# A change to a kernel

A Trainium2 kernel in Tile for eight cores. Each change is traced through the code before it is run; then its result is given, and at the end why.

## The inputs

From the reference program:

~~~python
D_MODEL = 1024
BATCH = 1
SEQ = 256
DEPTH = 2
N_HEADS = 8
HEAD_DIM = 64
QK_WIDTH = 2 * N_HEADS * HEAD_DIM
V_WIDTH = N_HEADS * 2 * HEAD_DIM
Q_BLOCK = 128
ATTN_SCALE = HEAD_DIM ** -0.5
CONV_WIDTH = 31
D_FF = 3584
N_EXPERTS = 8
TOP_K = 2
PLE_DIM = 256
N_EVEN = (DEPTH + 1) // 2
N_ODD = DEPTH // 2
NORM_EPS = 1e-6
LN_EPS = 1e-5
kernel_name = 'hybrid_diffattn_conformer_moe_ple'
~~~

The reference program's inputs, by name, type and shape, before any split over the cores:

~~~text
x: bfloat16 [1, 256, 1024]
p: bfloat16 [2, 1, 256, 256]
mix_norm_g: bfloat16 [2, 1024]
ffn_norm_g: bfloat16 [2, 1024]
attn_w_qkv: bfloat16 [1, 1024, 3072]
attn_w_o: bfloat16 [1, 1024, 1024]
attn_g_q: bfloat16 [1, 2, 64]
attn_g_k: bfloat16 [1, 2, 64]
attn_lam_q1: bfloat16 [1, 64]
attn_lam_k1: bfloat16 [1, 64]
attn_lam_q2: bfloat16 [1, 64]
attn_lam_k2: bfloat16 [1, 64]
attn_g_sub: bfloat16 [1, 128]
conv_w_pw1: bfloat16 [1, 1024, 2048]
conv_b_pw1: bfloat16 [1, 2048]
conv_w_dw: bfloat16 [1, 31, 1024]
conv_b_dw: bfloat16 [1, 1024]
conv_ln_g: bfloat16 [1, 1024]
conv_ln_b: bfloat16 [1, 1024]
conv_w_pw2: bfloat16 [1, 1024, 1024]
conv_b_pw2: bfloat16 [1, 1024]
ffn_w_gate: bfloat16 [1, 1024, 3584]
ffn_w_up: bfloat16 [1, 1024, 3584]
ffn_w_down: bfloat16 [1, 3584, 1024]
moe_w_router: bfloat16 [1, 1024, 8]
moe_b_router: bfloat16 [1, 8]
moe_w_gate: bfloat16 [1, 8, 1024, 3584]
moe_w_up: bfloat16 [1, 8, 1024, 3584]
moe_w_down: bfloat16 [1, 8, 3584, 1024]
ple_w_proj: bfloat16 [2, 256, 1024]
ple_norm_g: bfloat16 [2, 1024]
ple_gate_norm_g: bfloat16 [2, 1024]
ple_w_gate: bfloat16 [2, 1024, 1024]
~~~

## The kernel

This version passes the check below. Parts that the changes do not touch are left out, as marked.

~~~python
from concourse import mybir
import concourse.bass as bass
from concourse import dve_ops
C8 = ("core_a", "core_b", "hbm")
BF = mybir.dt.bfloat16
HF = mybir.dt.float16
I32 = mybir.dt.int32
U32 = mybir.dt.uint32
F32 = mybir.dt.float32
AF = mybir.ActivationFunctionType
OP = mybir.AluOpType
AX = mybir.AxisListType
GROUPS = [list(range(8))]
def input_shard_spec():
    return {
        "p": (None, None, C8, None),
        "conv_w_dw": (None, None, C8),
        "conv_b_dw": (None, C8),
        "attn_w_o": (None, C8, None),
        "ffn_w_gate": (None, None, C8),
        "ffn_w_up": (None, None, C8),
        "ffn_w_down": (None, C8, None),
# ... lines 23 to 26 left out
def kernel(tc, ins, outs):
    nc = tc.nc
    V, A, P, T, S = nc.vector, nc.scalar, nc.gpsimd, nc.tensor, nc.sync
    def dep(inst, on):
        tc.add_manual_dep(
            inst.ins, on.ins.name,
            mybir.DependencyInfo(mybir.DependencyClass.Sync, mybir.DependencyReason.DATA),
            reason="load after send",
        )
    with tc.sbuf_pool(name="sb", bufs=1) as sb, tc.sbuf_pool(name="wk", bufs=1) as wk, \
            tc.sbuf_pool(name="wk2", bufs=2) as wk2, \
            tc.psum_pool(name="ps", bufs=4) as psp, tc.psum_pool(name="yb", bufs=1) as ybp:
        def ps(shape, dt=F32):
            return psp.tile(shape, dt, name="ps", tag="ps")
        YB = [ybp.tile([128, 512], F32, name=f"yb{i}") for i in range(4)]
        pid = S.partition_id()
        mask = sb.tile([128, 256], BF, name="mask")
        V.memset(mask[:], 0.0)
        ident = sb.tile([128, 128], BF, name="ident")
# ... lines 46 to 50 left out
        def warm(n, rhs, bank=3, on=None):
            w = rhs.free_size()
            for _ in range(n):
                mm = T.matmul(YB[bank][:, 0:w], lhsT=ident[:], rhs=rhs, start=True, stop=True)
                if on is not None:
                    dep(mm, on)
        for _ in range(28):
            T.matmul(YB[3][:, 0:128], lhsT=mask[:, 0:128], rhs=mask[:, 0:128], start=True, stop=True)
        early = wk.tile([128, 6144], BF, name="early", tag="early")
# ... lines 60 to 63 left out
        vec = sb.tile([20, 128], BF, name="vec")
        row = sb.tile([1, 6, 128], BF, name="row")
        A.preload_act_table_set("natural_log_exp_and_others")
        S.dma_start(out=x_all[:, 0, :], in_=xs_[:, 0, :])
        V.memset(vec[:], 0.0)
        A.dma_start(out=vec[0:8, :], in_=ins["mix_norm_g"][0:1, :].rearrange("l (c p) -> (l c) p", p=128))
        S.dma_start(out=x_all[:, 1, :], in_=xs_[:, 1, :])
# ... lines 71 to 77 left out
        ln8 = sb.tile([8, 2, 128], BF, name="ln8")
        p_own = sb.tile([32, 2, 256], BF, name="p_own")
        dw_in = sb.tile([31, 128], BF, name="dw_in")
        wr = wk.tile([8, 1024], BF, name="wr", tag="gath")
        br = sb.tile([1, 8], BF, name="br")
        wo = wk2.tile([128, 1024], BF, name="wo", tag="xs")
        x0 = sb.tile([128, 256], BF, name="x0")
        gate_dep = [None]
        def load(out, in_):
            i = S.dma_start(out=out, in_=in_)
            if gate_dep[0] is not None:
                dep(i, gate_dep[0])
        NB = 4
        NV = 6
        W = []
        for i in range(NB):
            wgu_ = sb.tile([128, 8, 896], BF, name=f"wgu{i}")
            wd_ = sb.tile([128, 4, 1024], BF, name=f"wd{i}")
            V.memset(wd_[64:128, 3, :], 0.0)
            W.append((wgu_[:], wd_[:]))
        def load_ff(w, g, u, d, parts="gud"):
            wgu, wd = w
# ... lines 100 to 115 left out
        SQ = [sb.tile([128, 8192], BF, name=f"sq{i}") for i in range(2)]
        wd4 = sb.tile([128, 4, 1024], BF, name="wd4")
        V.memset(wd4[64:128, 3, :], 0.0)
        SQV = [t[:].rearrange("p (k c) -> p k c", k=8) for t in SQ]
        def load_sq(src, i, q0=0, q1=4):
            sr = src.rearrange("(k p) c -> p k c", p=128)
            for q in range(q0, q1):
                load(SQV[i][:, q * 2:q * 2 + 2, :], sr[:, q * 2:q * 2 + 2, :])
        SQE = [t[:, 0:7168].rearrange("p (k f) -> p k f", k=8) for t in SQ]
        ew = [W[1], W[2], W[3], W[0], (SQE[0], wd4[:]), (SQE[1], W[1][1]), (W[1][0], W[2][1]), (W[2][0], W[3][1])]
        def load_e(e, parts="gud"):
            load_ff(ew[e], ins["moe_w_gate"][0, e], ins["moe_w_up"][0, e], ins["moe_w_down"][0, e], parts)
# ... lines 128 to 131 left out
        S.dma_start(out=wo[:], in_=ins["attn_w_o"][0])
        P.dma_start(out=vec[9:10, :], in_=ins["conv_b_dw"][:, :])
        S.dma_start(out=vec[10:12, :],
                    in_=ins["conv_b_pw1"][0].rearrange("(two c) -> two c", two=2)[:, bass.ds(pid * 128, 128)])
# ... lines 136 to 154 left out
        idh = sb.tile([128, 128], HF, name="idh")
        V.tensor_copy(out=idh[:], in_=ident[:])
        idf = sb.tile([128, 128], F32, name="idf")
        V.tensor_copy(out=idf[:], in_=ident[:])
        onesf = sb.tile([1, 128], F32, name="onesf")
        V.memset(onesf[:], 1.0)
        onesb = sb.tile([1, 128], BF, name="onesb")
        V.memset(onesb[:], 1.0)
        inv128 = sb.tile([128, 1], BF, name="inv128")
        V.memset(inv128[:], 1.0 / 128)
        eps6 = sb.tile([128, 1], F32, name="eps6")
        V.memset(eps6[:], 1e-6)
        mhalf = sb.tile([128, 4], F32, name="mhalf")
        V.memset(mhalf[:], -0.5)
        def blocks(n, w, nm):
            t = sb.tile([n, 128], BF, name=nm)
            P.memset(t[:], 1.0)
            P.affine_select(out=t[:], in_=t[:], compare_op=OP.is_ge, fill=0.0, base=0, pattern=[[1, 128]],
                            channel_multiplier=-w)
            P.affine_select(out=t[:], in_=t[:], compare_op=OP.is_ge, fill=0.0, base=w - 1, pattern=[[-1, 128]],
                            channel_multiplier=w)
            return t
        iota = sb.tile([128, 513], HF, name="iota")
        P.iota(iota[:], pattern=[[1, 513]], base=0, channel_multiplier=0, allow_small_or_imprecise_dtypes=True)
        tri = sb.tile([128, 128], BF, name="tri")
# ... lines 180 to 182 left out
        ones = sb.tile([128, 128], BF, name="ones")
# ... lines 184 to 186 left out
        e32 = sb.tile([128, 32], F32, name="e32")
        V.tensor_reduce(out=e32[:], in_=idf[:].rearrange("p (j t) -> p t j", j=4), axis=AX.X, op=OP.add)
        m4 = sb.tile([128, 4, 32], F32, name="m4")
        V.tensor_scalar(out=m4[:], in0=e32[:].unsqueeze(1).to_broadcast([128, 4, 32]), scalar1=1.0 / 1024, scalar2=None, op0=OP.mult)
        e16 = sb.tile([128, 16], F32, name="e16")
        V.tensor_reduce(out=e16[:], in_=idf[:].rearrange("p (r t) -> p t r", r=8), axis=AX.X, op=OP.add)
        m8 = sb.tile([128, 8, 16], F32, name="m8")
        V.tensor_scalar(out=m8[:], in0=e16[:].unsqueeze(1).to_broadcast([128, 8, 16]), scalar1=1.0 / 1024, scalar2=None, op0=OP.mult)
        def sel(val, nm):
            t = sb.tile([128, 2, 32], BF, name=nm)
            V.memset(t[:], 0.0)
            for h in range(2):
                V.tensor_scalar(out=t[:, h, h * 16:(h + 1) * 16], in0=e16[:], scalar1=val, scalar2=None, op0=OP.mult)
            return t
# ... lines 201 to 203 left out
        def rsqrt(out, in_):
            n, m = in_.shape
            return P.tensor_tensor(out=out, in0=in_, in1=mhalf[0:n, 0:m], op=OP.pow)
# ... lines 207 to 209 left out
        vt = sb.tile([128, 20], F32, name="vt")
        V.tensor_copy(out=vt[:, 0:8], in_=vps_[:, 0:8])
        hT = wk2.tile([128, 8, 256], HF, name="hT", tag="xs")
# ... lines 213 to 221 left out
        ss = wk.tile([128, 2], F32, name="ss")
        junk = wk.tile([128, 1024], BF, name="junk", tag="ysrc")
        for b in range(2):
            A.activation(out=junk[:], in_=x_all[:, b, :], func=AF.Square, accum_out=ss[:, b:b + 1])
        rs = wk.tile([128, 2], F32, name="rs")
        V.tensor_scalar(out=rs[:], in0=ss[:], scalar1=1.0 / 1024, scalar2=1e-6, op0=OP.mult, op1=OP.add)
        ems = wk.tile([128, 2], F32, name="ems")
        V.tensor_scalar(out=ems[:], in0=rs[:], scalar1=1e-6, scalar2=None, op0=OP.mult)
        def lnexp(out, in_, **kw):
            A.activation(out=out, in_=in_, func=AF.Ln, **kw)
            last_exp[0] = A.activation(out=out, in_=out, func=AF.Exp, scale=-0.5)
        last_exp = [None]
        rs2 = wk.tile([128, 2], F32, name="rs2")
        lnexp(rs2[:], rs[:])
        gq1 = wk.tile([1, 128], F32, name="gq1")
# ... lines 237 to 239 left out
        gqk = wk.tile([128, 128], F32, name="gqk", tag="fb")
        gqk_op = V.tensor_copy(out=gqk[:], in_=gqp[:])
        qkT = sb.tile([128, 2, 256], HF, name="qkT")
        vv = sb.tile([128, 2, 128], HF, name="vv")
        qps = []
        for b in range(2):
            qp = ps([128, 256])
            for k in range(8):
                T.matmul(qp[:], lhsT=hT[:, k, b * 128:(b + 1) * 128], rhs=wqkv[:, k, 0:256], start=(k == 0), stop=(k == 7))
            qps.append(qp)
        vps2 = ps([128, 2, 128])
        for b in range(2):
# ... lines 252 to 254 left out
        wproj_ = wk.tile([128, 6144], BF, name="wproj", tag="early")
# ... lines 256 to 258 left out
        lp = wk.tile([1, 2, 64], F32, name="lp")
        lp_op = V.tensor_tensor(out=lp[:], in0=row[:, 2:6:2, 0:64], in1=row[:, 3:6:2, 0:64], op=OP.mult)
        dep(lp_op, gqk_op)
        ls = wk.tile([1, 2], F32, name="ls")
        V.tensor_reduce(out=ls[:], in_=lp[:], axis=AX.X, op=OP.add)
        le = wk.tile([1, 2], F32, name="le")
        A.activation(out=le[:], in_=ls[:], func=AF.Exp)
        nl = wk.tile([1, 1], F32, name="nl")
        V.tensor_tensor(out=nl[:], in0=le[:, 1:2], in1=le[:, 0:1], op=OP.subtract)
        V.tensor_scalar(out=nl[:], in0=nl[:], scalar1=-0.2, scalar2=None, op0=OP.add)
        nlam = sb.tile([128, 1], F32, name="nlam")
# ... lines 270 to 273 left out
        for b in range(2):
            sq = wk2.tile([128, 256], F32, name="sqqk", tag="sl")
            A.activation(out=sq[:], in_=qps[b][:, 0:256], func=AF.Square)
            s4 = wk2.tile([128, 4], F32, name="s4")
            V.tensor_reduce(out=s4[:], in_=sq[:].rearrange("p (c d) -> p c d", c=4), axis=AX.X, op=OP.add)
            r4 = wk2.tile([128, 4], F32, name="r4")
            lnexp(r4[:], s4[:], scale=1.0 / 64, bias=ems[:, b:b + 1])
            r4s.append(r4)
        for b in range(2):
            qp, r4 = qps[b], r4s[b]
            qn = wk2.tile([128, 4, 64], HF, name="qn")
# ... lines 285 to 299 left out
        aT = sb.tile([128, 2, 256], HF, name="aT")
        sps, rls, pes = [], [], []
        for b in range(2):
            n = 128 * (b + 1)
            sp = [YB[2 * b + c][:, 0:256] for c in range(2)]
            for c in range(2):
                T.matmul(sp[c][:, 0:n], lhsT=qkT[c * 64:(c + 1) * 64, 0, b * 128:(b + 1) * 128],
                         rhs=qkT[c * 64:(c + 1) * 64, 1, 0:n], start=True, stop=False)
                T.matmul(sp[c][:, 0:n], lhsT=ident[:], rhs=mask[:, 256 - n:256], start=False, stop=True)
            sps.append(sp)
        wps = ps([128, 256])
        for _ in range(12):
            T.matmul(wps[:], lhsT=ident[:], rhs=qkT[:, 0, :], start=True, stop=True)
        for b in range(2):
            n = 128 * (b + 1)
            nm = wk2.tile([128, 2], F32, name="nm")
            l2 = wk2.tile([128, 2], F32, name="l2")
            pe = wk2.tile([128, 2, 256], F32, name="pe", tag="act")
            for c in range(2):
                V.tensor_reduce(out=nm[:, c:c + 1], in_=sps[b][c][:, 0:n], axis=AX.X, op=OP.max, negate=True)
                A.activation(out=pe[:, c, 0:n], in_=sps[b][c][:, 0:n], func=AF.Exp, bias=nm[:, c:c + 1],
                             accum_out=l2[:, c:c + 1])
            rls.append(l2)
            pes.append(pe)
        for b in range(2):
            n = 128 * (b + 1)
            pe = pes[b]
            rl = wk2.tile([128, 2], F32, name="rl")
# ... lines 328 to 330 left out
            at = wk2.tile([128, 256], HF, name="at")
# ... lines 332 to 342 left out
        gs8 = sb.tile([128, 1], F32, name="gs8")
# ... lines 344 to 347 left out
        wrf = sb.tile([128, 8, 8], F32, name="wrf")
        V.tensor_tensor(out=wrf[:], in0=wrp[:].rearrange("p e k -> p k e"),
                        in1=vt[:, 12:20].unsqueeze(2).to_broadcast([128, 8, 8]), op=OP.mult)
        oT = sb.tile([128, 256], HF, name="oT")
        osq = sb.tile([128, 256], BF, name="osq")
# ... lines 353 to 363 left out
        ro = wk.tile([128, 2], F32, name="ro")
        lnexp(ro[:], osp[:], bias=eps6[:, 0:1])
        last_trigger = [None]
        def alltoall(dst, src):
            with tc.collective(replica_groups=GROUPS, shared_outs=[dst[:]], sems=1) as cc:
                inc = cc.remote_dma_broadcast_einops(dst[:], src[:], remote_sem=cc.sems[0],
                                                     rearrange="R (S t) h d -> S (R t) h d")
                cc.wait_inc(cc.sems[0], inc, acquire=[dst[:]])
        def alltoall2(dst, dsts, srcs):
            with tc.collective(replica_groups=GROUPS, shared_outs=[dst[:]], sems=2) as cc:
                incs = []
                for i in range(2):
                    incs.append(cc.remote_dma_broadcast_einops(dsts[i], srcs[i], remote_sem=cc.sems[i],
                                                               rearrange="R (S t) d -> S (R t) d"))
                for i in range(2):
                    cc.wait_inc(cc.sems[i], incs[i], acquire=[dsts[i]])
        def allgather(dst, src, tile):
            with tc.collective(replica_groups=GROUPS, shared_outs=[tile[:]], sems=1) as cc:
                inc = cc.remote_dma_broadcast_einops(dst, src, remote_sem=cc.sems[0],
                                                     repeat="R (a t) d -> S (R t) a d", sizes={"a": 8})
                last_trigger[0] = cc.last_trigger
                cc.wait_inc(cc.sems[0], inc, acquire=[tile[:]])
        def reduce_q(ydst, s):
            xp = ps([128, 256])
            for j in range(4):
                for h in range(2):
                    T.matmul(xp[32 * j:32 * j + 32, :], lhsT=s[:, h, :], rhs=ydst[:, h, j * 256:(j + 1) * 256],
                             start=(h == 0), stop=(h == 1), tile_position=(0, 32 * j))
            return xp
        ysrc = wk.tile([128, 2, 1024], HF, name="ysrc", tag="ysrc")
# ... lines 394 to 404 left out
        ydst = wk.tile([128, 2, 1024], HF, name="ydst", tag="ydst")
        alltoall(ydst, ysrc)
        load_sq(ins["ple_w_gate"][0], 0, 1, 2)
        gq = sb.tile([128, 8, 256], BF, name="gq")
# ... lines 409 to 414 left out
        lnq = sb.tile([128, 2, 128], BF, name="lnq")
        A.copy(out=lnq[:], in_=lnp_[:])
        ehs = sb.tile([128, 2, 256], F32, name="ehs")
        es = sb.tile([128, 2], F32, name="es")
        def ple_e():
            pTs = []
            for i in range(2):
# ... lines 422 to 424 left out
                pT = wk2.tile([128, 2, 32], BF, name="pT")
                V.tensor_copy(out=pT[:], in_=pp[:])
                pTs.append(pT)
            warm(3, x1b[0][:, 0:256])
            for i in range(2):
# ... lines 430 to 438 left out
                jk = wk.tile([128, 256], BF, name="sqe")
                last_e[0] = A.activation(out=jk[:], in_=ehs[:, i, :], func=AF.Square, accum_out=es[:, i:i + 1])
        x1b, last_e = [None], [None]
        dwT = sb.tile([128, 31], F32, name="dwT")
        bgh = sb.tile([128, 1], F32, name="bgh")
        unat = sb.tile([128, 30 + 256], HF, name="unat")
# ... lines 445 to 451 left out
        x1 = wk.tile([128, 256], F32, name="x1", tag="xa")
        gate_dep[0] = V.tensor_tensor(out=x1[:], in0=xp[:], in1=x0[:], op=OP.add)
        last_pow = [None]
        def token_rstd(x, out=None, fill=4):
            j_ = wk.tile([128, 256], BF, name="sqj")
            s1 = wk.tile([128, 1], F32, name="s1")
# ... lines 458 to 461 left out
            if out is None:
                out = wk.tile([128, 1], F32, name="r2")[:]
            r1 = wk.tile([128, 1], F32, name="r1")
# ... lines 465 to 467 left out
        def ple_norm():
            mp = ps([128, 2])
            T.matmul(mp[:], lhsT=m4[:].rearrange("p j t -> p (j t)"), rhs=es[:], start=True, stop=True)
            r1 = wk.tile([128, 2], F32, name="re1")
            V.tensor_scalar(out=r1[:], in0=mp[:], scalar1=1e-6, scalar2=4.0, op0=OP.add, op1=OP.mult)
            r2 = wk.tile([128, 2], F32, name="re2")
            rsqrt(r2[:], r1[:])
            for i in range(2):
                V.scalar_tensor_tensor(out=ehs[:, i, :], in0=ehs[:, i, :], scalar=r2[:, i:i + 1], in1=gq[:, PLE0 + i, :],
                                       op0=OP.mult, op1=OP.mult)
        def gained(x, g, scale=1.0 / 64, h=None):
            if h is None:
                h = wk.tile([128, 256], HF, name="hq")
            V.scalar_tensor_tensor(out=h[:], in0=x[:], scalar=scale, in1=gq[:, g, :], op0=OP.mult, op1=OP.mult)
            return h
        def send_normed(x, g, fill=4):
            msg = gained(x, g)
            rr = token_rstd(x, fill=fill)
            ha_ = wk.tile([128, 8, 256], HF, name="ha", tag="gath")
            ra_ = wk.tile([128, 2, 1], F32, name="ra")
            with tc.collective(replica_groups=GROUPS, shared_outs=[ha_[:], ra_[:]], sems=2) as cc:
                inc = cc.remote_dma_broadcast_einops(ha_[:], msg[:], remote_sem=cc.sems[0],
                                                     repeat="R (a t) d -> S (R t) a d", sizes={"a": 8})
                inc2 = cc.remote_dma_broadcast_einops(ra_[:], rr[0:32, :], remote_sem=cc.sems[1],
                                                      repeat="R (h t) d -> S (R t) h d", sizes={"h": 2})
                last_trigger[0] = cc.last_trigger
                gate_dep[0] = last_pow[0]
                cc.wait_inc(cc.sems[0], inc, acquire=[ha_[:]])
                cc.wait_inc(cc.sems[1], inc2, acquire=[ra_[:]])
            return (ha_, ra_), msg
        def gather_T(got):
            ha_, ra_ = got
            src = ha_[:].rearrange("p (j h) d -> p j h d", j=4)
            dgs = wk.tile([128, 2, 128], HF, name="dgs")
            for h in range(2):
                V.tensor_scalar(out=dgs[:, h, :], in0=idh[:], scalar1=ra_[:, h, :], scalar2=None, op0=OP.mult)
            hT = wk2.tile([128, 8, 256], HF, name="hT", tag="xs")
# ... lines 505 to 523 left out
        diag_ = wk.tile([128, 6144], BF, name="diag", tag="early")
# ... lines 525 to 531 left out
        FC = ((0, 128), (128, 128), (256, 128), (384, 64))
        def conv_diags(k0, k1, on):
            for k in range(k0, k1):
                if k % 2 == 0:
                    dep(V.tensor_scalar(out=diag[:, k, :], in0=ident[:], scalar1=dwT[:, k:k + 1], scalar2=None, op0=OP.mult), on)
                else:
                    dep(P.tensor_scalar(out=diag[:, k, :], in0=ident[:], scalar1=dwT[:, k:k + 1], scalar2=None, op0=OP.mult), t2)
        def ffn(w, hT):
            wgu, wd = w
            act = wk2.tile([128, 4, 256], HF, name="act")
            def mm(out, c0):
                for k in range(8):
                    T.matmul(out, lhsT=wgu[:, k, c0:c0 + 128], rhs=hT[:, k, :], start=(k == 0), stop=(k == 7))
            def silu(c, fn, g):
                sl = wk2.tile([128, 256], F32, name="sl")
                A.activation(out=sl[0:fn, :], in_=g, func=AF.Silu)
                return sl
            def mul(c, p, sl, up):
                return V.scalar_tensor_tensor(out=act[p:p + 64, c, :], in0=sl[p:p + 64, :], scalar=1.0 / 16, in1=up,
                                              op0=OP.mult, op1=OP.mult)
            prev = ps([128, 256])
            mm(prev[:], 384)
            sl3 = wk.tile([128, 256], F32, name="sl3", tag="fb")
# ... lines 555 to 573 left out
        def reduce_scatter(yp, dt, s, between=None):
            ysrc = wk.tile([128, 2, 1024], dt, name="ysrc", tag="ysrc")
            ydst = wk.tile([128, 2, 1024], dt, name="ydst", tag="ydst")
# ... lines 577 to 594 left out
        x2 = wk.tile([128, 256], F32, name="x2", tag="xb")
        gate_dep[0] = V.tensor_tensor(out=x2[:], in0=xp[:], in1=x1[:], op=OP.add)
        def q_matmul(xT, w):
            zp = ps([128, 256])
            for k in range(8):
                for j in range(4):
                    T.matmul(zp[32 * j:32 * j + 32, :], lhsT=xT[:, k, :], rhs=w[:, k, j * 256:(j + 1) * 256],
                             start=(k == 0), stop=(k == 7), tile_position=(0, 32 * j))
            return zp
        def q_T(h, dt, idn):
            tp = ps([128, 2, 128], dt)
            for b in range(2):
                T.transpose(tp[:, b, :], h[:, b * 128:(b + 1) * 128], idn[:])
            xT = wk.tile([128, 4, 2, 32], dt, name="xT" + str(dt)[-4:])
            V.tensor_copy(out=xT[:].rearrange("p j b t -> p b j t"), in_=tp[:].rearrange("p b (j t) -> p b j t", j=4))
            return xT[:].rearrange("p j b t -> p (j b) t")
        def ple(i, x, w, eh, name, tag, dt=F32):
            xT = q_T(gained(x, GATE0 + i, 1.0 / 128), HF, idh)
            r = token_rstd(x, fill=2)
            zp = q_matmul(xT, w)
            if i == 0:
                warm(12, w[:, 0, 0:256])
            z = wk.tile([128, 256], F32, name="z", tag="fa")
            A.activation(out=z[:], in_=zp[:], func=AF.Tanh, scale=r)
            y = wk.tile([128, 256], F32, name=name, tag=tag)
            V.scalar_tensor_tensor(out=y[:], in0=z[:], scalar=1.0, in1=eh, op0=OP.add, op1=OP.mult)
            y2 = y if dt is F32 else wk.tile([128, 256], dt, name="y2")
            V.tensor_tensor(out=y2[:], in0=y[:], in1=x[:], op=OP.add)
            return y2
# ... lines 624 to 634 left out
        tg = wk.tile([128, 256], F32, name="tg", tag="fa")
        A.activation(out=tg[:], in_=gp1[:], func=AF.Tanh, scale=0.5, bias=bgh[:, 0:1])
        tg1 = wk.tile([128, 256], F32, name="tg1", tag="fb")
# ... lines 638 to 643 left out
        acc = wk.tile([128, 256], F32, name="acc", tag="fa")
# ... lines 645 to 651 left out
        cT = sb.tile([128, 2, 128], HF, name="cT")
# ... lines 653 to 655 left out
        c_src = sb.tile([128, 2, 128], HF, name="c_src")
        c_dst = sb.tile([128, 2, 128], HF, name="c_dst")
# ... lines 658 to 665 left out
        st = wk.tile([128, 2, 2], F32, name="st")
        V.tensor_reduce(out=st[:, 0, :], in_=c_dst[:], axis=AX.X, op=OP.add)
        cj = wk.tile([128, 128], BF, name="cj")
# ... lines 669 to 673 left out
        ln = sb.tile([128, 4, 2], F32, name="ln")
# ... lines 675 to 678 left out
        un = wk.tile([128, 2, 128], F32, name="un", tag="fa")
        sw = wk.tile([128, 2, 128], HF, name="sw")
# ... lines 681 to 693 left out
        swT = wk.tile([128, 8, 2, 16], HF, name="swT")
        V.tensor_copy(out=swT[:].rearrange("p r h t -> p h r t"), in_=swp[:].rearrange("p h (r t) -> p h r t", r=8))
        x3b = wk.tile([128, 256], F32, name="x3b", tag="fb")
# ... lines 697 to 699 left out
        x4 = wk.tile([128, 256], F32, name="x4", tag="xb")
        V.tensor_tensor(out=x4[:], in0=x4p[:], in1=x3b[:], op=OP.add)
        h4m = sb.tile([128, 264], BF, name="h4m")
# ... lines 703 to 705 left out
        brb = sb.tile([32, 8], F32, name="brb")
# ... lines 707 to 713 left out
        rhalf = sb.tile([32, 1], F32, name="rhalf")
        V.tensor_scalar(out=rhalf[:], in0=r4t[0:32, :], scalar1=1.0 / 128, scalar2=None, op0=OP.mult)
        V.tensor_scalar(out=h4m[:, 0:256], in0=h4b[:], scalar1=r4t, scalar2=None, op0=OP.mult)
        lg = sb.tile([32, 8], F32, name="lg")
        lg_op = V.scalar_tensor_tensor(out=lg[:], in0=rp[:], scalar=rhalf[:, 0:1], in1=brb[:], op0=OP.mult, op1=OP.add)
        mx = sb.tile([32, 8], F32, name="mx")
        V.max(out=mx[:], in_=lg[:])
        nm12 = sb.tile([32, 1], F32, name="nm12")
        V.tensor_reduce(out=nm12[:], in_=mx[:, 0:2], axis=AX.X, op=OP.add, negate=True)
        ixu = sb.tile([32, 8], U32, name="ixu")
        V.max_index(out=ixu[:], in_max=mx[:], in_values=lg[:])
        tg2 = sb.tile([32, 8], F32, name="tg2")
        A.activation(out=tg2[:], in_=lg[:], func=AF.Tanh, scale=2.0, bias=nm12[:, 0:1])
        ixf = sb.tile([32, 2], F32, name="ixf")
        V.tensor_copy(out=ixf[:], in_=ixu[:, 0:2])
        g1 = sb.tile([32, 8], F32, name="g1")
        V.tensor_scalar(out=g1[:], in0=iota[0:32, 0:8], scalar1=ixf[:, 0:1], scalar2=None, op0=OP.is_equal)
        g2 = sb.tile([32, 8], F32, name="g2")
        V.scalar_tensor_tensor(out=g2[:], in0=iota[0:32, 0:8], scalar=ixf[:, 1:2], in1=g1[:], op0=OP.is_equal, op1=OP.add)
        gate_dep[0] = V.scalar_tensor_tensor(out=h4m[0:32, 256:264], in0=tg2[:], scalar=1.0, in1=g2[:], op0=OP.add, op1=OP.mult)
        h4a = wk.tile([128, 4, 2, 264], BF, name="h4a", tag="gath")
        warm(16, h4b[:], on=lg_op)
        allgather(h4a[:].rearrange("p j h d -> p (j h) d"), h4m[:], h4a)
        load_e(2, "a")
        load_e(3, "d")
        load_e(4, "gud")
        gates = h4a[:, 0, :, 256:264]
        m = sb.tile([128, 2, 8], BF, name="m")
# ... lines 742 to 748 left out
        WHY = "column sums of a 256-row 0/1 matrix with at most two ones in a row"
        def load_counts(et, src):
            _, vals = nc.values_load_multi_w_load_instructions(
                src, engines=(et,), min_val=0, max_val=512, skip_runtime_bounds_check_because=WHY)
            return vals
        ET = mybir.EngineType
        cT1 = sb.tile([1, 8], I32, name="cT1")
        V.tensor_scalar(out=cT1[:], in0=cntp[0:1, :], scalar1=1.0, scalar2=None, op0=OP.max)
        posm = sb.tile([128, 2, 8], F32, name="posm")
        V.scalar_tensor_tensor(out=posm[:], in0=posp[:], scalar=1.0, in1=m[:], op0=OP.add, op1=OP.mult)
        def one_hot(e):
            pe_ = wk2.tile([128, 2, 256], BF, name="pe_")
            for h in range(2):
                o_, i_ = pe_[:, h, :], iota[:, 1:257]
                if e:
                    o_, i_ = o_.shape_from_register(SH[e][1].s1), i_.shape_from_register(SH[e][1].s1)
                V.tensor_scalar(out=o_, in0=i_, scalar1=posm[:, h, e:e + 1], scalar2=None, op0=OP.is_equal)
            return pe_
# ... lines 767 to 771 left out
        oA_, oV_ = [], []
        last_mul, hold = [None], [None]
        offs = sb.tile([128, 8], F32, name="offs")
        V.memset(offs[:, 0:1], 0.0)
        def offsets():
            V.tensor_tensor_scan(out=offs[:, 1:8], data0=ones[:, 0:7], data1=cntp[:, 0:7], initial=0.0,
                                 op0=OP.mult, op1=OP.add)
            ci = sb.tile([1, 8], I32, name="ci")
            V.tensor_copy(out=ci[:], in_=offs[0:1, :])
            return ci
        class Shapes:
            pass
        SH = {}
        def shape_regs(e):
            sh = []
            for eng, vals in ((T, cT_), (V, cV_), (A, cA_)):
                r = Shapes()
                r.s1 = eng.shape_register(e % 3)
                regs, shs = [r.s1], [[(1, vals[e])]]
                if eng is not T:
                    r.s2 = eng.shape_register(3 + e % 3)
                    regs.append(r.s2)
                    shs.append([(1, vals[e]), (256, 2)])
                eng.move_shape(regs, shs)
                sh.append(r)
            SH[e] = sh
        yT_ = wk.tile([128, 6144], BF, name="yT", tag="early")
        yT = yT_[:].rearrange("p (k s) -> p k s", k=8)
        G = sb.tile([128, 4, 256], BF, name="G")
        def moe_gather(e, pe_):
            rT, rV, rA = SH[e]
            xs = wk2.tile([128, 8, 256], BF, name="xs")
            for k2 in range(4):
                yield xs
                xp_ = YB[2 + k2 % 2][:].rearrange("p (a b) -> p a b", a=2) if e else ps([128, 2, 256])[:]
                for kk in range(2):
                    k = 2 * k2 + kk
                    for h in range(2):
                        T.matmul(xp_[:, kk, :].shape_from_register(rT.s1), lhsT=h4a[:, k // 2, h, k % 2 * 128:k % 2 * 128 + 128],
                                 rhs=pe_[:, h, :].shape_from_register(rT.s1), start=(h == 0), stop=(h == 1))
                o_, i_ = xs[:, 2 * k2:2 * k2 + 2, :], xp_
                if e and k2 < 2:
                    V.tensor_copy(out=o_.shape_from_register(rV.s2), in_=i_.shape_from_register(rV.s2))
                else:
                    A.activation(out=o_.shape_from_register(rA.s2), in_=i_.shape_from_register(rA.s2), func=AF.Copy)
            yield xs
        def moe_act(e, xs, nxt):
            wgu = ew[e][0]
            rT, rV, rA = SH[e]
            act = acts[e % 2]
            def mm(out, c0):
                for k in range(8):
                    T.matmul(out.shape_from_register(rT.s1), lhsT=wgu[:, k, c0:c0 + 128],
                             rhs=xs[:, k, :].shape_from_register(rT.s1), start=(k == 0), stop=(k == 7))
            def silu(sl, g):
                return A.activation(out=sl.shape_from_register(rA.s1), in_=g.shape_from_register(rA.s1), func=AF.Silu)
            def mul(c, p, sl, up):
                return V.custom_op(dve_ops.TENSOR_MUL_SAT, out=act[p:p + 64, c, :].shape_from_register(rV.s1),
                                   in0=sl[p:p + 64, :].shape_from_register(rV.s1), in1=up.shape_from_register(rV.s1),
                                   s0=3.3e38, s1=-3.3e38)
            prev = ps([128, 2, 256])
            mm(prev[:, 1, :], 384)
            sl3 = wk.tile([128, 256], F32, name="sl3", tag="fb")
            silu(sl3[0:64, :], prev[0:64, 1, :])
            for c in range(3):
                if c == 1 and 0 < e < 7:
                    moe_down(e - 1, (0, 1), (0, 1))
                if c == 2:
                    next(nxt)
                    next(nxt)
                gu = ps([128, 2, 256])
                mm(gu[:, 0, :], c * 128)
                mm(gu[:, 1, :], 512 + c * 128)
                sl = wk2.tile([128, 256], F32, name="sl")
                si = silu(sl[:], gu[:, 0, :])
                if c == 1:
                    hold[0] = si
                mul(c, 0, sl, prev[64:128, 1, :])
                on = mul(c, 64, sl, gu[0:64, 1, :])
                prev = gu
                if e == 5 and c == 0:
                    gate_dep[0] = on
            last_mul[0] = mul(3, 0, sl3, prev[64:128, 1, :])
        yts = []
        def transposed(m2):
            if not yts:
                for i in range(2):
                    yts.append(wk2.tile([128, 2, 1024], BF, name="yt", tag="xs"))
            for i in range(2):
                tp = ps([128, 2, 256], BF)
                for b in range(2):
                    for kk in range(2):
                        T.transpose(tp[:, b, kk * 128:(kk + 1) * 128],
                                    yT[:, 2 * m2 + kk, (2 * i + b) * 128:(2 * i + b + 1) * 128], ident[:])
                (A.copy if i else V.tensor_copy)(out=yts[i][:, :, m2 * 256:(m2 + 1) * 256], in_=tp[:])
        def moe_down(e, ms, banks):
            wd = ew[e][1]
            act = acts[e % 2]
            rT, rV, rA = SH[e]
            for m2, bank in zip(ms, banks):
                yp_ = YB[bank][:].rearrange("p (a b) -> p a b", a=2)
                for mm in range(2):
                    mc = 2 * m2 + mm
                    for c in range(4):
                        dm = T.matmul(yp_[:, mm, :].shape_from_register(rT.s1), lhsT=wd[:, c, mc * 128:(mc + 1) * 128],
                                      rhs=act[:, c, :].shape_from_register(rT.s1), start=(c == 0), stop=(c == 3))
                if m2 == 1 or e == 7 and m2 == 3:
                    V.tensor_copy(out=yT[:, 2 * m2:2 * m2 + 2, bass.ds(oV_[e], 256)], in_=yp_)
                else:
                    ev = A.activation(out=yT[:, 2 * m2:2 * m2 + 2, bass.ds(oA_[e], 256)], in_=yp_, func=AF.Copy)
                    if e in (1, 2):
                        gate_dep[0] = ev
        def combine_weights():
            sl8 = sb.tile([128, 2, 8], F32, name="sl8")
            dep(V.tensor_tensor(out=sl8[:], in0=offs[:].unsqueeze(1).to_broadcast([128, 2, 8]), in1=m[:], op=OP.mult),
                last_mul[0])
            V.tensor_tensor(out=sl8[:], in0=sl8[:], in1=posm[:], op=OP.add)
            hl = sb.tile([128, 2, 4], F32, name="hl")
            V.tensor_reduce(out=hl[:, :, 0:1], in_=sl8[:], axis=AX.X, op=OP.max)
            V.tensor_reduce(out=hl[:, :, 1:2], in_=sl8[:], axis=AX.X, op=OP.add)
            V.tensor_tensor(out=hl[:, :, 1], in0=hl[:, :, 1], in1=hl[:, :, 0], op=OP.subtract)
            gw = sb.tile([128, 2, 8], F32, name="gw")
            V.tensor_tensor(out=gw[:], in0=sl8[:], in1=hl[:, :, 0:1].to_broadcast([128, 2, 8]), op=OP.is_equal)
            V.tensor_tensor(out=gw[:], in0=gw[:], in1=gates, op=OP.mult)
            V.tensor_reduce(out=hl[:, :, 2:3], in_=gw[:], axis=AX.X, op=OP.add)
            dep(V.tensor_reduce(out=hl[:, :, 3:4], in_=gates, axis=AX.X, op=OP.add), last_mul[0])
            V.tensor_tensor(out=hl[:, :, 3], in0=hl[:, :, 3], in1=hl[:, :, 2], op=OP.subtract)
            gt = wk.tile([128, 2, 2, 512], BF, name="gt", tag="ysrc")
            for h in range(2):
                for i in range(2):
                    P.tensor_scalar(out=gt[:, h, i, :], in0=iota[:, 1:513], scalar1=hl[:, h, i:i + 1],
                                    scalar2=hl[:, h, 2 + i:3 + i], op0=OP.is_equal, op1=OP.mult)
            return gt
        def scatter_matrix(gt):
            for b2 in range(2):
                gp_ = ps([128, 2, 256])
                for bb in range(2):
                    b = 2 * b2 + bb
                    for h in range(2):
                        for i in range(2):
                            T.matmul(gp_[:, bb, h * 128:(h + 1) * 128], lhsT=gt[:, h, i, b * 128:(b + 1) * 128], rhs=ident[:],
                                     start=(i == 0), stop=(i == 1))
                V.tensor_copy(out=G[:, 2 * b2:2 * b2 + 2, :], in_=gp_[:])
        acts = [wk2.tile([128, 4, 256], BF, name="acte", tag="act") for _ in range(2)]
        for t in acts:
            P.memset(t[64:128, 3, :], 0.0)
        shape_regs(0)
        *_, xs = moe_gather(0, pe0)
        for e in range(8):
            if e < 7:
                shape_regs(e + 1)
                if e == 0:
                    ci = offsets()
                pe_ = one_hot(e + 1)
                if e == 0:
                    oA_ = load_counts(ET.Activation, ci[0:1, :])
                    oV_ = load_counts(ET.DVE, ci[0:1, :])
            nxt = moe_gather(e + 1, pe_) if e < 7 else iter(range(4))
            next(nxt)
            moe_act(e, xs, nxt)
            *_, xs = nxt
            if 0 < e < 7:
                moe_down(e - 1, (2, 3), (0, 1))
            if e == 6:
                scatter_matrix(gt)
                moe_down(6, range(4), range(4))
            if e == 3:
                gt = combine_weights()
            if 1 <= e < 4:
                load_e(e + 4, "gud" if e < 3 else "guh")
        moe_down(7, range(4), range(4))
        load_sq(ins["ple_w_gate"][1], 0)
        for m2 in range(4):
            transposed(m2)
        ysrc = wk.tile([128, 2, 2, 512], BF, name="ysrc", tag="ysrc")
        ydst = wk.tile([128, 2, 2, 512], BF, name="ydst", tag="ydst")
        for n in range(2):
            for h in range(2):
                for c0, c1 in (((0, 256), (256, 512)) if n and h else ((0, 512),)):
                    yp = ps([128, 512]) if c0 else YB[n * 2 + h]
                    for b in range(4):
                        T.matmul(yp[:, 0:c1 - c0], lhsT=G[:, b, h * 128:(h + 1) * 128],
                                 rhs=yts[b // 2][:, b % 2, n * 512 + c0:n * 512 + c1], start=(b == 0), stop=(b == 3))
                    (A.copy if h and not c0 else V.tensor_copy)(out=ysrc[:, n, h, c0:c1], in_=yp[:, 0:c1 - c0])
        with tc.collective(replica_groups=GROUPS, shared_outs=[ydst[:]], sems=2) as cc:
            incs = []
            for n in range(2):
                incs.append(cc.remote_dma_broadcast_einops(ydst[:, n], ysrc[:, n], remote_sem=cc.sems[n],
                                                           rearrange="R (S t) h d -> S (R t) h d"))
            for n in range(2):
                cc.wait_inc(cc.sems[n], incs[n], acquire=[ydst[:, n]])
        warm(16, ysrc[:, 1, 0, 0:256], 0)
        xp = ps([128, 256])
        for j in range(4):
            for h in range(2):
                T.matmul(xp[32 * j:32 * j + 32, :], lhsT=selH[:, h, :], rhs=ydst[:, j // 2, h, j % 2 * 256:j % 2 * 256 + 256],
                         start=(h == 0), stop=(h == 1), tile_position=(0, 32 * j))
        x5 = wk.tile([128, 256], F32, name="x5", tag="xa")
        V.tensor_tensor(out=x5[:], in0=xp[:], in1=x4[:], op=OP.add)
        x6 = ple(1, x5, gate1, ehs[:, 1, :], "x6", "xb", BF)
        o_all = wk.tile([128, 4, 2, 256], BF, name="o_all", tag="gath")
        allgather(o_all[:].rearrange("p j h d -> p (j h) d"), x6[:], o_all)
        ov = outs[0][0].rearrange("(r h t) (j d) -> h r t j d", r=8, h=2, j=4)
        for h in range(2):
            S.dma_start(out=ov[h], in_=o_all[:, :, h, :])
~~~

## The check

Each version is built for the chip and then run in the instruction-level simulator with its race detector on. The run must end, and the outputs must be finite and agree with the reference within bounds. A version can fail by a data race, a semaphore race, a deadlock, NaN or inf, wrong values, a read of memory that it has not written, or a refusal by the build. The simulator fills memory that was never written with NaN and refuses most reads of bytes that still belong to an earlier tile. Tile gives a tile its slot at its first write; tiles of one tag take their slots in the order in which the code first writes them, while other ready work may be reordered; a deadlock over slots is found when the kernel is built. The race detector takes semaphore waits and drains, with what follows from them, as order. Queue order serves between TensorE's matmuls and transposes, except in the row-tile case below; on another engine it does not order a compute instruction's write after an earlier compute instruction's read, whatever the distance. It also counts as data races, when nothing orders them, two engines on one PSUM bank and 32-partition quadrant, reads included; two matmuls from different row tiles of one tiling mode into one bank and quadrant; and two Pool instructions in which different Q7 cores both read or both write the same 16 partitions, the cores being counted from each operand's start partition. A wait on an engine's compute instruction covers its earlier compute instructions. Most reads of SBUF or PSUM bytes last written under another tensor's name are refused, padding included.

## Change 1, to the kernel above

~~~diff
--- before.py
+++ after.py
@@ -970,7 +970,14 @@
         V.tensor_tensor(out=x5[:], in0=xp[:], in1=x4[:], op=OP.add)
         x6 = ple(1, x5, gate1, ehs[:, 1, :], "x6", "xb", BF)
         o_all = wk.tile([128, 4, 2, 256], BF, name="o_all", tag="gath")
-        allgather(o_all[:].rearrange("p j h d -> p (j h) d"), x6[:], o_all)
+        xv = x6[:].rearrange("(j h t) d -> h j t d", j=4, h=2)
+        with tc.collective(replica_groups=GROUPS, shared_outs=[o_all[:]], sems=2) as cc:
+            incs = []
+            for h in range(2):
+                incs.append(cc.remote_dma_broadcast_einops(o_all[:, :, h, :], xv[h], remote_sem=cc.sems[h],
+                                                           repeat="R j t d -> S (R t) j d"))
+            for h in range(2):
+                cc.wait_inc(cc.sems[h], incs[h], acquire=[o_all[:, :, h, :]])
         ov = outs[0][0].rearrange("(r h t) (j d) -> h r t j d", r=8, h=2, j=4)
         for h in range(2):
             S.dma_start(out=ov[h], in_=o_all[:, :, h, :])
~~~

### Trace

1. The diff has one hunk, at the kernel's tail.
 - The call `allgather(o_all..., x6[:], o_all)` is removed, together with its one semaphore and its assignment to `last_trigger[0]`.
 - `xv` is added, a view of `x6` with dims h, j, t, d of sizes 2, 4, 16, 256.
 - A collective with `sems=2` is added. It makes two sends, `xv[h]` to `o_all[:, :, h, :]`, then two waits.
 - The tile `o_all` (tag `gath`), the view `ov` and the two stores are unchanged. No PSUM bank is touched.

2. Index map of the removed call. It used `R (a t) d -> S (R t) a d` with a=8 on `x6[:]`, which is [128,256]. Source partition 16a+t goes to destination partition 16R+t, slot a. The destination view `p (j h) d` makes a = 2j+h.

3. Index map of the new sends. The view `"(j h t) d -> h j t d"` with j=4, h=2 gives t=16, and the source partition is 32j+16h+t.
 - h=0, j=0, t=0: partition 0 goes to slot (0,0).
 - h=0, j=2, t=5: partition 69 goes to slot (2,0). The old a was 4, which is j=2, h=0.
 - h=1, j=3, t=15: partition 127 goes to slot (3,1). The old a was 7.
 The two maps are equal for all 128 partitions.

4. Shapes. `xv[h]` is [4,16,256]. With R=8 in front, `R j t d -> S (R t) j d` yields 128 × 4 × 256. `o_all[:, :, h, :]` is [128,4,256]. Both sides are BF, since `ple(1, ..., BF)` returns `y2` of that dtype. Are `sizes` missing? The only composite group is (R t), and both of its sizes are known: R from the eight cores of `GROUPS`, t from the source's own dim. The printed `rearrange=` calls also omit `sizes`.

5. Is the source pattern legal? In `xv[h]`, dim 0 steps 32 partitions and dim 1 steps one. The Trainium skill, in "DMA: Bandwidth & Descriptors", warns that an SBUF-side DMA pattern whose later dim steps whole partitions mis-addresses, because only dim 0 selects the partition. If `xv[h]` reached one plain DMA unchanged, t would walk inside a row and read bytes beyond `x6`. It does not go to `dma_start`, though. It goes to `remote_dma_broadcast_einops`, whose job is to map source partitions onto (R t). For one sender, the old string asks for t outermost with 8 steps of 16 partitions. The new one asks for t outermost with 4 steps of 32 partitions, starting at 0 or 16. After the einops mapping both need the same partition regrouping, so the helper has to resolve partition-stepping dims in either case. What remains open is whether it accepts a source split before the call. The printed lines do not show the helper and the skill pages do not describe it, so this stays a risk and not a finding.

6. Do the two sends overlap? In each partition, h=0 writes elements [512j, 512j+256) and h=1 writes [512j+256, 512j+512). For j=0 these are 0..255 and 256..511; for j=3 they are 1536..1791 and 1792..2047. They are disjoint. Across senders, R writes partitions 16R..16R+15, also disjoint. Runs are 512 bytes.

7. Semaphores. Send 0 increments `cc.sems[0]` and send 1 increments `cc.sems[1]`; each wait takes its own `incs[h]`. One semaphore per send in flight means neither send's early engine completions can fill the other's count. The skill's DMA page names sharing as the way such a count passes too soon. A swapped index would be a fault, but both loops use the same `h`.

8. Reads after arrival. Store h reads `in_=o_all[:, :, h, :]`, exactly the region acquired by wait h. Store 0 may start while send 1 still lands, and by step 6 the bytes differ. The two acquires together cover all of `shared_outs=[o_all[:]]`, so no byte is read unacquired.

9. Can a peer write the `gath` slot while its old contents are in use? The earlier tile of that tag is `h4a`, read by the MoE gathers and by `gates`. `shared_outs=[o_all[:]]` still declares the whole tile, as the removed helper did with `tile[:]`, so the handshake before remote writes covers both sends. The collective of `ydst` also carries two sends under one `shared_outs`.

10. The source `x6` is written whole by the last `tensor_tensor` in `ple` under the name `y2`, and both sends read it afterwards. Nothing writes it again. The lost `last_trigger[0]` assignment has no reader in the lines after it. The `repeat` sends have no deadlock of their own: every core issues both before either wait.

11. Weighing. The map, bytes, semaphores and acquires all close. The riskiest new access is the read of `xv[h]`, with partitions stepped by 32 and then by 1. Its mapping is resolved by `repeat="R j t d -> S (R t) j d"`, which places t on the partition dim of the destination. If the builder refuses the pre-split view, the failure would be at build, with mis-addressing the lesser alternative. The forecast is a pass, with that reservation.

Verdict before the run: it passes the check (chance of passing: 66 in 100).

### Result

The version was refused by the build.

~~~text
AssertionError: an SBUF operand that walks partition rows in a dim other than its first is built with AP.rearrange_multi_partition, not passed as a plain AP: AP(tensor=Tile(name='y2_2781', shape=VecI64([128, 256]), dtype=dt.bfloat16, base_partition=0, manual_sbuf_range=None, manual_base_name=None, donated_from=None), offset=0, ap=[[8192, 4], [256, 16], [1, 256]], const_val=None, runtime_checks=(), dep_tracking_offset=None)
~~~

## Trying a fix

The refused operand is y2, the tile that `ple` returns as `x6`. Its pattern has 4 steps of 8192, 16 of 256 and 256 of 1; a row is 256 elements, so j steps 32 partitions and t steps one. That is `xv[0]`, offset 0, set off by the added `x6[:].rearrange("(j h t) d -> h j t d", ...)`. Step 5 left this acceptance open as a risk. Splitting by h always picks 16 of every 32 partitions. A repair has to supply sources whose partitions are one run, with the grouping left to the helper's string. Halves by j do so: partitions 64n to 64n+63, with a=4, fill slots 4n to 4n+3. Each store must then split by n too. `rearrange_multi_partition` would keep h, but no printed line shows its use.

~~~diff
--- before.py
+++ after.py
@@ -971,13 +971,14 @@
         x6 = ple(1, x5, gate1, ehs[:, 1, :], "x6", "xb", BF)
         o_all = wk.tile([128, 4, 2, 256], BF, name="o_all", tag="gath")
-        xv = x6[:].rearrange("(j h t) d -> h j t d", j=4, h=2)
         with tc.collective(replica_groups=GROUPS, shared_outs=[o_all[:]], sems=2) as cc:
             incs = []
+            for n in range(2):
+                incs.append(cc.remote_dma_broadcast_einops(
+                    o_all[:, 2 * n:2 * n + 2].rearrange("p j h d -> p (j h) d"), x6[64 * n:64 * n + 64, :],
+                    remote_sem=cc.sems[n], repeat="R (a t) d -> S (R t) a d", sizes={"a": 4}))
+            for n in range(2):
+                cc.wait_inc(cc.sems[n], incs[n], acquire=[o_all[:, 2 * n:2 * n + 2]])
+        ov = outs[0][0].rearrange("(r h t) (j d) -> h r t j d", r=8, h=2, j=4)
+        for n in range(2):
             for h in range(2):
-                incs.append(cc.remote_dma_broadcast_einops(o_all[:, :, h, :], xv[h], remote_sem=cc.sems[h],
-                                                           repeat="R j t d -> S (R t) j d"))
-            for h in range(2):
-                cc.wait_inc(cc.sems[h], incs[h], acquire=[o_all[:, :, h, :]])
-        ov = outs[0][0].rearrange("(r h t) (j d) -> h r t j d", r=8, h=2, j=4)
-        for h in range(2):
-            S.dma_start(out=ov[h], in_=o_all[:, :, h, :])
+                S.dma_start(out=ov[h][:, :, 2 * n:2 * n + 2, :], in_=o_all[:, 2 * n:2 * n + 2, h, :])
~~~

Each source is now a plain run of 64 partitions, and the string is the one that `allgather` used, with a=4 in place of 8. Slot 4n+a receives partition 64n+16a+t, as before. Two sends, two semaphores and two disjoint acquires remain, and each of four stores reads inside one acquired half. The new risks are a source that starts at partition 64 and the sliced output view. Both look ordinary, so a pass is likely. Chance of passing: 88 in 100.

The patched version was refused by the build.

~~~text
ValueError: Unable to balance aps with more than 3 dims for APs out and o_all_2783 with shapes [8, 16, 2, 256] and [128, 2, 1, 256]; aps [[32768, 8], [1024, 16], [256, 2], [1, 256]] and [[2048, 128], [512, 2], [1, 1], [1, 256]]
Generated at kernel.py:984
ant_traceback:   File "test.py", line 546, in test_kernel
_ret = kernel(tc, ins, outs)
File "kernel.py", line 984, in kernel
S.dma_start(out=ov[h][:, :, 2 * n:2 * n + 2, :], in_=o_all[:, 2 * n:2 * n + 2, h, :])
[cut]
~~~

### A second try, on top of the first

The first fault is gone: the build took both sends and stopped at line 984, the store that the first try rewrote, so its patch fell short there. The output side of the message is 8 steps of 32768, 16 of 1024, 2 of 256 and 256 of 1. Before, all four j filled a 1024-element row, so 16 rows were one run and the output folded to two dims. With two j only 512 of each 1024 elements are named; the rows no longer fold, and r, t and the columns of 512 stay apart. The tile side is 128 partitions by 2 steps of 512 by 256, so j must stay a dim too: r, t, j, d make four. A repair has to drop one. Storing one j per DMA leaves r, t and d, and keeps each store inside one half.

~~~diff
--- before.py
+++ after.py
@@ -980,5 +980,5 @@
                 cc.wait_inc(cc.sems[n], incs[n], acquire=[o_all[:, 2 * n:2 * n + 2]])
         ov = outs[0][0].rearrange("(r h t) (j d) -> h r t j d", r=8, h=2, j=4)
-        for n in range(2):
+        for j in range(4):
             for h in range(2):
-                S.dma_start(out=ov[h][:, :, 2 * n:2 * n + 2, :], in_=o_all[:, 2 * n:2 * n + 2, h, :])
+                S.dma_start(out=ov[h][:, :, j, :], in_=o_all[:, j, h, :])
~~~

Each store now has an output of 8 by 16 by 256 and a tile side of 128 by 256, which balances to three dims. The eight stores cover every j and h once; those with j of 0 or 1 read the first acquired half, the others the second. The output view's 8 by 16 beside the tile's 128 partitions was there before the change too. What remains open is a later stage's view of the half sends, so a pass is likely but not sure. Chance of passing: 84 in 100.

The patched version passed the check.

The run confirms that both sends with `a=4` and the eight stores pass the check; the patched version was not run on a chip. The patch cures the fault for the check and adds no order. It gives up the split by h and the two stores. "Each store must then split by n too" is false: stores by h over both halves would read the same bytes, only waiting for both acquires. "A repair has to supply sources whose partitions are one run" is too strong: the message itself names `AP.rearrange_multi_partition`, which no run tried.

## Why change 1 failed

The rule comes from the message: an SBUF operand may walk partition rows only in its first dim, unless it is built with `AP.rearrange_multi_partition`. The Trainium skill, in "DMA: Bandwidth & Descriptors", gives the related rule that the partition is taken from dim 0 alone. Before the change, `allgather` passed `x6[:]` with its partitions in one dim, and the split stood only in the string `"R (a t) d -> S (R t) a d"`, where the helper made it.

The second refusal came from the first try's stores, not from the change. The two sides of a DMA are balanced against each other, and the build refuses a pair that still needs more than three dims. The stores of the kernel before the change were protected because each named whole output rows.

On a chip. The build refuses this version, so no program exists and nothing reaches a chip.

The trace in hindsight. Step 5 went wrong. It found the exact pattern and the rule against it, then set it aside because "the helper has to resolve partition-stepping dims in either case". That was assumed. The printed calls show a difference: `x6[:]`, `msg[:]` and `rr[0:32, :]` reach the helper with partitions in one dim, and any split is written inside the string. No send whose source is printed takes a view that had already split the partitions. Together with the dim 0 rule, that made the view itself suspect; that the build refuses it is known from the message.

Step 11 ranked a build refusal as a reservation and still forecast a pass. It also credited `repeat="R j t d -> S (R t) j d"` with resolving the mapping, but the refusal is about the operand itself. Steps 2, 3 and 7 hold, but an index map and a semaphore pairing say nothing about whether the operand is accepted. The patched version keeps two sends with a semaphore each, and passes once the split stands in the string again.

To carry over. When a change passes a rearranged view of an SBUF tile as an operand, as the source of a remote send here, write out its [step, count] pairs; if a dim after the first steps a whole number of rows and the view is not built with `AP.rearrange_multi_partition`, expect a refusal, however correct the index map is.
